# A change to a kernel

A Trainium2 kernel in Tile for eight cores. Each change is traced through the code before it is run; then its result is given, and at the end why.

## The inputs

From the reference program:

~~~python
D_MODEL = 1024
BATCH = 1
SEQ = 512
DEPTH = 1
CHUNK = 64
N_META = 16
LEAD_PAD = CHUNK - N_META
A_HEADS = 16
A_KV_HEADS = 4
A_GROUP = A_HEADS // A_KV_HEADS
A_HEAD_DIM = 64
WINDOW = 128
WINDOW_CHUNKS = WINDOW // CHUNK
G_HEADS = 8
G_DK = 128
G_DV = 128
CONV_K = 4
FFN_HIDDEN = -(-8 * D_MODEL // (3 * 256)) * 256
ALPHA = (2 * DEPTH) ** 0.25
BETA_INIT = (8 * DEPTH) ** -0.25
A_Q = A_HEADS * A_HEAD_DIM
A_KV = A_KV_HEADS * A_HEAD_DIM
G_QK = G_HEADS * G_DK
G_VW = G_HEADS * G_DV
SPLITS = (A_Q, A_KV, A_KV, G_QK, G_QK, G_VW, G_VW, G_HEADS, G_HEADS, D_MODEL, D_MODEL)
SPLIT_IDX = [int(i) for i in np.cumsum(SPLITS)[:-1]]
PROJ_WIDTH = int(sum(SPLITS))
CONV_CH = 2 * G_QK + G_VW
kernel_name = "hybrid_swa_sink_gdn_gated_merge_deepnorm"
_drawn_inputs = setup_float32
def setup_float32(seed: int = 0) -> dict:
    key = jax.random.key(0)
    ks = jax.random.split(key, 24)
    f32 = jnp.float32
    def nrm(k, shape, scale):
        return jax.random.normal(k, shape, f32) * scale
    dt = jnp.exp(jax.random.uniform(ks[9], (DEPTH, G_HEADS), f32, math.log(1e-3), math.log(1e-1)))
    return {
        'x': nrm(ks[0], (BATCH, SEQ, D_MODEL), 1.0),
        'meta': nrm(ks[1], (N_META, D_MODEL), 1.0),
        'ln_in_g': 1.0 + nrm(ks[2], (D_MODEL,), 0.02),
        'ln_in_b': nrm(ks[3], (D_MODEL,), 0.02),
        'w_in': nrm(ks[4], (DEPTH, D_MODEL, PROJ_WIDTH), D_MODEL ** -0.5),
        'b_in': nrm(ks[5], (DEPTH, PROJ_WIDTH), 0.02),
        'attn_sinks': nrm(ks[6], (DEPTH, A_HEADS), 1.0),
        'conv_w': nrm(ks[7], (DEPTH, CONV_K, CONV_CH), CONV_K ** -0.5),
        'a_log': jnp.log(jax.random.uniform(ks[8], (DEPTH, G_HEADS), f32, 1.0, 16.0)),
        'dt_bias': dt + jnp.log(-jnp.expm1(-dt)),
        'gdn_norm_g': 1.0 + nrm(ks[10], (DEPTH, G_DV), 0.02),
        'w_branch_a': nrm(ks[11], (DEPTH, A_Q, D_MODEL), BETA_INIT * A_Q ** -0.5),
        'w_branch_b': nrm(ks[12], (DEPTH, G_VW, D_MODEL), BETA_INIT * G_VW ** -0.5),
        'w_out': nrm(ks[13], (DEPTH, D_MODEL, D_MODEL), BETA_INIT * D_MODEL ** -0.5),
        'b_out': nrm(ks[14], (DEPTH, D_MODEL), 0.02),
        'ln1_g': 1.0 + nrm(ks[15], (DEPTH, D_MODEL), 0.02),
        'ln1_b': nrm(ks[16], (DEPTH, D_MODEL), 0.02),
        'w_ffn_in': nrm(ks[17], (DEPTH, D_MODEL, 2 * FFN_HIDDEN), D_MODEL ** -0.5),
        'w_ffn_out': nrm(ks[18], (DEPTH, FFN_HIDDEN, D_MODEL), BETA_INIT * FFN_HIDDEN ** -0.5),
        'ln2_g': 1.0 + nrm(ks[19], (DEPTH, D_MODEL), 0.02),
        'ln2_b': nrm(ks[20], (DEPTH, D_MODEL), 0.02),
    }
def setup_float32(seed=0):
    import zlib
    import numpy as np
    out = dict(_drawn_inputs(seed))
    spreads = {}
    factors = {'meta': 4.492,
     'ln_in_b': 2.799,
     'b_in': 8.0,
     'attn_sinks': 200.0,
     'gdn_norm_g': 27.684,
     'b_out': 3.285,
     'ln1_g': 2.746,
     'ln1_b': 2.758,
     'ln2_g': 22.744,
     'ln2_b': 23.696,
     'w_branch_a': 5.884}
    for name, (base, spread) in spreads.items():
        noise = np.random.default_rng([zlib.crc32(name.encode()), seed]).standard_normal(out[name].shape)
        drawn = base * np.exp(spread * noise) if base else spread * noise
        out[name] = __import__('jax').numpy.asarray(drawn.astype(out[name].dtype))
    for name, factor in factors.items():
        out[name] = (out[name] * factor).astype(out[name].dtype)
    return out
def setup_inputs():
    return {k: jnp.asarray(v).astype(jnp.bfloat16) for k, v in setup_float32(0).items()}
~~~

## The kernel

This version passes the check below. Parts that the changes do not touch are left out, as marked.

~~~python
from concourse import mybir
import concourse.bass as bass
BF = mybir.dt.bfloat16
F32 = mybir.dt.float32
AF = mybir.ActivationFunctionType
ALU = mybir.AluOpType
AX = mybir.AxisListType
GROUPS = [list(range(8))]
ALL = ("core_a", "core_b", "hbm")
ALPHA = 2.0 ** 0.25
NEG = -1.0e30
TAGS = {"w_k": ("w2k", 7), "w_v": ("w2k", 7), "w_q": ("w2k", 7), "w_aq": ("w2k", 7), "w_ga": ("w2k", 7), "w_gb": ("w2k", 7), "w_z": ("w2k", 7),
        "Y": ("Y", 4), "TT": ("TT", 4), "Tn": ("Tn", 2), "sg": ("sg", 2),
        "kTth": ("th", 2), "vTth": ("th", 2), "qTth": ("th", 2),
        "wakd": ("a2k", 3), "Qb": ("a2k", 3), "Pe": ("a2k", 3), "Pn": ("a2k", 3), "PT": ("a2k", 3),
        "tg": ("f2k", 2), "xc": ("f2k", 2),
        "w_branch_a": ("w16k", 1), "part": ("w16k", 1), "tmpA": ("t1", 1)}
def input_shard_spec():
    return {"w_ffn_out": (None, ALL, None), "x": (None, ALL, None), "meta": (ALL, None), "attn_sinks": (None, ALL),
            "dt_bias": (None, ALL), "a_log": (None, ALL)}
class Timed:
    LAT = {"PE": 0.2, "ACT": 0.15, "DVE": 0.15, "POOL": 0.15}
    def __init__(self, eng, name, clk, cur):
        self.eng, self.name, self.clk, self.cur = eng, name, clk, cur
    def cost(self, op, a, k):
# ... lines 26 to 36 left out
        if self.name == "ACT":
            cols = sum(hasattr(k.get(x), "free_size") for x in ("bias", "scale"))
            return 0.085 + 0.00072 * n + 0.093 * cols + (0.075 if "accum_out" in k else 0.0)
        if self.name == "DVE":
            if op == "tensor_reduce":
                n = 432
            return 0.065 + (0.00104 if psum else 0.00055) * n
        if ALU.pow in a:
            return 0.35 + 0.158 * n
        return 0.14 + 0.0019 * n
    def __getattr__(self, op):
        f = getattr(self.eng, op)
        def call(*a, **k):
            r = f(*a, **k)
            start = max(self.clk[self.name], self.cur["ready"])
            self.clk[self.name] = start + self.cost(op, a, k)
            self.cur["fin"] = max(self.cur["fin"], self.clk[self.name] + self.LAT[self.name])
            return r
        return call
def kernel(tc, ins, outs):
    nc = tc.nc
    pid = nc.partition_id()
    with tc.sbuf_pool(name="sb", bufs=1) as sb, tc.psum_pool(name="ps", bufs=8) as psm, tc.manual_schedule():
        build(tc, nc, pid, ins, outs[0], sb, psm)
def build(tc, nc, pid, ins, out, sb, psm):
# ... lines 62 to 64 left out
    V, S, G, PE, LD = Timed(nc.vector, "DVE", clk, cur), Timed(nc.scalar, "ACT", clk, cur), Timed(nc.gpsimd, "POOL", clk, cur), Timed(nc.tensor, "PE", clk, cur), nc.sync
    uid = [0]
    def T(shape, dt=BF, name="t"):
        uid[0] += 1
        if name in TAGS:
            tag, n_ = TAGS[name]
            return sb.tile(shape, dt, name=f"{name}_{uid[0]}", tag=tag, bufs=n_)
        return sb.tile(shape, dt, name=f"{name}_{uid[0]}")
    def P(dt=F32, name="p"):
        uid[0] += 1
        return psm.tile([128, 512 if dt == F32 else 1024], dt, name=f"{name}_{uid[0]}", tag="bank")
    def mm(o, l, r, start=True, stop=True, **kw):
        return PE.matmul(o, l, r, start=start, stop=stop, **kw)
    def after(inst, on):
        tc.add_manual_dep(inst.ins, on.ins.name, mybir.DependencyInfo(mybir.DependencyClass.Sync, mybir.DependencyReason.DATA), reason="hold")
# ... lines 80 to 84 left out
    prc = [h[:].rearrange("p r f -> p (r f)")[:, 0:2048].rearrange("p (i c) -> p i c", i=2) for h in (hA, hB)]
    fin = h1T
    dsts = {"hA": hA[:], "hB": hB[:], "rya": rya[:], "rgt": rgt[:], "ybr": ybr[:]}
    flat = [h[:].rearrange("p r f -> p (r f)") for h in h1T]
    for e_ in range(2):
# ... lines 90 to 96 left out
    with tc.collective(replica_groups=GROUPS, shared_outs=list(dsts.values()), sems=len(dsts)) as cc:
        sem = dict(zip(dsts, cc.sems))
        def send(key, src, **pat):
            inc = cc.remote_dma_broadcast_einops(dsts[key], src, remote_sem=sem[key], **pat)
            cc.wait_inc(sem[key], inc, acquire=[dsts[key]])
        xa = T([66, 1024], name="xa")
        rl = T([16, 128], name="rl")
# ... lines 104 to 111 left out
        LD.dma_start(out=xa[0:64, :], in_=ins["x"][0, :, :])
        S.preload_act_table_set("natural_log_exp_and_others")
        S.dma_start(out=xa[64:66, :], in_=ins["meta"][:, :])
        S.dma_start(out=rl[0:8, :], in_=ins["ln_in_g"].rearrange("(k p) -> k p", p=128))
        S.dma_start(out=rl[8:16, :], in_=ins["ln_in_b"].rearrange("(k p) -> k p", p=128))
        S.dma_start(out=r1[:, 66:67], in_=ins["dt_bias"][:, :])
        S.dma_start(out=r1[:, 67:68], in_=ins["a_log"][:, :])
        ident = T([128, 128], BF, "ident")
        G.affine_select(ident[:], onesb[:], pattern=[[-1, 128]], compare_op=ALU.is_equal, fill=0.0, base=0, channel_multiplier=1)
        G.dma_start(out=ra[0:4, :], in_=b_in[0, 1536:1536 + 4096].rearrange("(k c) -> k c", c=1024)[:, bass.ds(pid * 128, 128)])
        G.dma_start(out=ra[4:16, :], in_=ins["conv_w"][0].rearrange("j (k c) -> j k c", c=1024)[:, :, bass.ds(pid * 128, 128)])
        G.dma_start(out=r1[:, 0:64], in_=b_in[0:1, bass.ds(kv * 64 + 1280, 64)])
        with nc.allow_non_contiguous_dma(reason="single values"):
            G.dma_start(out=r1[:, 64:66].unsqueeze(2), in_=b_in[0:1, 5632:5648].rearrange("o (a c) -> o a c", c=8)[:, :, bass.ds(pid, 1)])
        def wsrc(off, width):
            return w_in[0, :, bass.ds(off, width)].rearrange("(k p) c -> p k c", p=128)
        def wload(col0, name):
            t_ = T([128, 8, 128], name=name)
            return t_, LD.dma_start(out=t_[:], in_=wsrc(pid * 128 + col0, 128))
        w_k, _ = wload(2560, "w_k")
        wv2 = T([128, 8, 66], name="wv2")
        LD.dma_start(out=wv2[:, :, 0:64], in_=wsrc(kv * 64 + 1280, 64))
# ... lines 134 to 136 left out
        epsa = T([128, 1], F32, "epsa")
# ... lines 138 to 140 left out
        mhalf = T([128, 16], F32, "mhalf")
# ... lines 142 to 149 left out
        for n_ in "kvq":
            bufs[n_] = T([128, 531], name="cb" + n_)
            V.memset(bufs[n_][:, 0:3], 0.0)
        warm = P(name="warm")
        def spin(n, w=512):
            for _ in range(n):
                mm(warm[:, 0:w], wz[:, 0:128], wz[:, 0:w])
# ... lines 157 to 185 left out
        def H(k):
            return hv[k // 4][:, k % 4]
        def hall(k):
            return H(k)[:, :, 0:64]
        def hmeta(k):
            return H(k)[:, :, 64:66]
        def htok(k, r_):
            return H(k)[:, r_, 0:64]
        hmr = T([128, 8, 128], name="hmr")
        def hmr_copy():
            for kh in range(2):
                V.tensor_copy(hmr[:, 4 * kh:4 * kh + 4, :].rearrange("p k (c r m) -> p k c r m", c=8, m=2),
                              hv[kh][:, :, :, 64:66].unsqueeze(2).to_broadcast([128, 4, 8, 8, 2]))
# ... lines 199 to 212 left out
        U = T([128, 128], BF, "U")
        G.affine_select(U[:], onesb[:], pattern=[[1, 128]], compare_op=ALU.is_ge, fill=0.0, base=0, channel_multiplier=-1)
        SL = T([128, 128], BF, "SL")
# ... lines 216 to 218 left out
        def blockdiag(b, name):
            t_ = T([128, 128], BF, name)
            n = 128 // b
            G.affine_select(t_[:].rearrange("p (a b) -> p a b", b=b), onesb[:].rearrange("p (a b) -> p a b", b=b),
                            pattern=[[-b, n], [0, b]], compare_op=ALU.is_ge, fill=0.0, base=0, channel_multiplier=1)
            G.affine_select(t_[:].rearrange("p (a b) -> p a b", b=b), t_[:].rearrange("p (a b) -> p a b", b=b),
                            pattern=[[b, n], [0, b]], compare_op=ALU.is_ge, fill=0.0, base=b - 1, channel_multiplier=-1)
            return t_
        bd = {b: blockdiag(b, f"bd{b}") for b in (8, 16, 32, 64)}
        bd[128] = onesb
# ... lines 229 to 234 left out
        LD.dma_start(out=w_ak[:], in_=wsrc(kv * 64 + 1024, 64))
        LD.dma_start(out=rb[0:2, :], in_=b_in[0, 5648:5648 + 2048].rearrange("(k c) -> k c", c=1024)[:, bass.ds(pid * 128, 128)])
        LD.dma_start(out=rb[2:3, :], in_=b_in[0:1, bass.ds(pid * 128, 128)])
        LD.dma_start(out=rb[3:4, 0:64], in_=b_in[0:1, bass.ds(kv * 64 + 1024, 64)])
        LD.dma_start(out=rb[3:4, 64:128], in_=b_in[0:1, bass.ds(kv * 64 + 1024, 64)])
        LD.dma_start(out=rb[4:5, :], in_=ins["gdn_norm_g"][0:1, :])
        LD.dma_start(out=r1[:, 68:70], in_=ins["attn_sinks"][:, :])
        LD.dma_start(out=r1[:, 128:256], in_=b_in[0:1, bass.ds(pid * 128 + 4608, 128)])
        w_ga, _ = wload(5648, "w_ga")
        w_gb, _ = wload(6672, "w_gb")
        w_z, _ = wload(4608, "w_z")
        rw = T([1, 1024], name="rw")
        LD.dma_start(out=rw[:], in_=ins["b_out"][0:1, :])
        pieces = []
        def wfull(name):
            t_ = T([128, 8, 1024], name=name)
            for k in range(0, 8, 2):
                pieces.append(LD.dma_start(out=t_[:, k:k + 2, :], in_=ins[name][0, k * 128:(k + 2) * 128, :].rearrange("(k p) c -> p k c", p=128)))
            return t_
        Wa = wfull("w_branch_a")
# ... lines 255 to 258 left out
        for k in range(0, 8, 4):
            for w_, o_ in ((wfg, 0), (wfu, 2816)):
                pieces.append(LD.dma_start(out=w_[:, k:k + 4, :], in_=ins["w_ffn_in"][0, k * 128:(k + 4) * 128, bass.ds(pid * 352 + o_, 352)].rearrange("(k p) c -> p k c", p=128)))
        wfo = T([128, 3, 1024], name="wfo")
        pieces.append(LD.dma_start(out=wfo[:, 0:2, :], in_=ins["w_ffn_out"][0, 0:256, :].rearrange("(k p) c -> p k c", p=128)))
        pieces.append(LD.dma_start(out=wfo[0:96, 2, :], in_=ins["w_ffn_out"][0, 256:352, :]))
        for i in range(3, len(pieces)):
            after(pieces[i], pieces[i - 3])
        gb1 = T([128, 2, 512], name="gb1")
        gb2 = [T([128, 2, w_], name="gb2") for w_ in (256, 128)]
        rows_ = []
        for i_, n_ in enumerate(("g", "b")):
            for hf in range(2):
                rows_.append(LD.dma_start(out=gb1[hf * 64:(hf + 1) * 64, i_, :], in_=ins["ln1_" + n_][0, hf * 512:(hf + 1) * 512].partition_broadcast(64)))
            for g, w_ in enumerate((256, 128)):
                p_ = 128 * w_ // 1024
                for o_ in range(1024 // w_):
                    rows_.append(LD.dma_start(out=gb2[g][o_ * p_:(o_ + 1) * p_, i_, :], in_=ins["ln2_" + n_][0, o_ * w_:(o_ + 1) * w_].partition_broadcast(p_)))
        def half(k, s):
            return H(k)[:, 4 * s:4 * s + 4, :]
        pk2 = [P(name="pk") for _ in range(2)]
        def proj_k_part(s, ks):
            for k in ks:
                mm(pk2[s][:, 0:264], w_k[:, k, :], half(k, s), start=(k == 0), stop=(k == 7))
        for s in range(2):
            proj_k_part(s, range(4))
        pav = P(name="pav")
        pavv = pav[:, 0:330].rearrange("p (t c) -> p t c", c=66)
        for t in range(5):
# ... lines 288 to 293 left out
            mm(pavv[:, t, 65:66], onesb[0:1, :], r1[:, 66:67], start=False, stop=False)
            mm(pavv[:, t, :], onesb[0:1, :], r1[:, 0:66], start=False, stop=True)
        sh, sh_t, threads = {}, {}, []
        for e_ in clk:
            clk[e_] = 0.0
        free = [0.0] * 5
        KEEP = {"m": 0, "f": 1, "d": 2}
        PEN = {0: 0.0, 1: 0.05, 2: 0.1, 3: 0.15, 4: 0.2}
        due = {}
        def spawn(gen, prio, indep=False):
            th_ = dict(gen=gen, prio=prio, indep=indep, ready=cur["fin"], name=gen.__name__)
            r_ = next(gen)
            th_["eng"], th_["cond"] = (r_, None) if isinstance(r_, str) else r_
            threads.append(th_)
        def put(k_, v_=True):
            sh[k_] = v_
            cur["puts"].append(k_)
        def rel(b_, n=1):
            cur["rels"] += [b_] * n
        def B(b_, name, dt=F32):
            free.sort()
            free.pop(0)
            return P(dt, name)
        def got(*keys, bank=None, n=1):
            def cond():
                if any(k_ not in sh_t for k_ in keys):
                    return None
                c_ = max([sh_t[k_] for k_ in keys] + [0.0])
                if bank is not None:
                    if len(free) < n + KEEP[bank]:
                        return None
                    c_ = max(c_, sorted(free)[n - 1])
                return c_
            return cond
        def run():
            while threads:
# ... lines 330 to 358 left out
                else:
                    th_["eng"], th_["cond"] = (r_, None) if isinstance(r_, str) else r_
        def on_act():
            return max(clk["ACT"], cur["ready"]) <= max(clk["DVE"], cur["ready"])
        def cpa(o_, i_):
            (cps if on_act() else cpv)(o_, i_)
        def bc4(c_):
            return c_.unsqueeze(2).to_broadcast([128, 4, 128])
        def r4(p_):
            return p_[:, 0:512].rearrange("p (t c) -> p t c", t=4)
        def tl(a, t):
            return a[:, 16 + t * 128:16 + (t + 1) * 128]
        def evac_half(n_, s, ps, bcol, on_act):
            src = ps[:, 0:264].rearrange("p (r t) -> p r t", t=66)
            d_ = bufs[n_][:, 19 + 256 * s:19 + 256 * (s + 1)].rearrange("p (r t) -> p r t", t=64)
            m_ = bufs[n_][:, 3 + 8 * s:11 + 8 * s].rearrange("p (r t) -> p r t", t=2)
            if on_act:
                S.activation(d_, src[:, :, 0:64], AF.Identity, bias=bcol)
                S.activation(m_, src[:, :, 64:66], AF.Identity, bias=bcol)
            else:
                V.tensor_scalar(d_, src[:, :, 0:64], bcol, None, ALU.add)
                V.tensor_scalar(m_, src[:, :, 64:66], bcol, None, ALU.add)
        def proj_k():
            for s in range(2):
                yield "PE"
                proj_k_part(s, range(4, 8))
                put(f"k{s}", pk2[s])
        def conv_silu(n_, jc, out_, b_, prio):
            th = T([128, 528], name=out_ + "th")
            o_ = T([128, 528], name=out_)
            fin_ = cur["fin"]
            for s in range(2):
                spawn(conv_half(n_, jc, out_, b_, s, th, o_), prio)
                threads[-1]["ready"] = fin_
            sh[out_ + "_"] = o_
            yield "DVE", got(out_ + "0", out_ + "1")
            put(out_, o_)
        def conv_half(n_, jc, out_, b_, s, th, o_):
            c_ = slice(264 * s, 264 * s + 264)
            yield "PE", got(bank=b_)
            p_ = B("f", "pc")
            for j in range(4):
                mm(p_[:, 0:264], dg[:, j * 3 + jc, :], bufs[n_][:, 264 * s + j:264 * s + j + 264], start=(j == 0), stop=(j == 3))
            yield "ACT", got("tbl")
            S.activation(th[:, c_], p_[:, 0:264], AF.Tanh, scale=0.5)
            yield "DVE"
            V.scalar_tensor_tensor(o_[:, c_], th[:, c_], 1.0, p_[:, 0:264], ALU.add, ALU.mult)
            rel("f")
            put(f"{out_}{s}")
        def gbcast(mask, p_):
            for t in range(4):
                sl = slice(t * 128, (t + 1) * 128)
                for i in range(2):
                    mm(p_[:, sl], lah[:, i, t:t + 1].to_broadcast([128, 128]), U[:], start=(i == 0), stop=False)
                mm(p_[:, sl], ident[:], mask[:], start=False)
# ... lines 414 to 477 left out
        def decay_T():
            yield "PE", got("Dm1", bank="f")
            pET = B("f", "pET", BF)
            for t in range(4):
                PE.transpose(pET[:, t * 128:(t + 1) * 128], Dm[:, t, :], ident[:])
            yield "DVE"
            V.tensor_tensor(DmT[:], r4(pET), ident[:].unsqueeze(1).to_broadcast([128, 4, 128]), ALU.add)
            rel("f")
            put("DmT")
# ... lines 487 to 501 left out
        def keys_k():
# ... lines 503 to 535 left out
            NM = T([16, 1, 16], name="NM")
# ... lines 537 to 542 left out
        def k_norm(ve):
            yield "POOL"
            r = T([128, 5], F32, "r")
            G.tensor_tensor(r[:], ve[:], mhalf[:, 0:5], ALU.pow)
            put("r")
            yield "DVE"
            V.scalar_tensor_tensor(cV, beta, 0.5, r[:], ALU.mult, ALU.mult)
            put("cV")
        VK = T([128, 4, 256], name="VK")
# ... lines 552 to 588 left out
        AT = T([128, 4, 128], name="AT")
# ... lines 590 to 636 left out
        def dense_full(names, who="dense_full"):
            for n_, w, t_ in names:
                due[who] = t_
                yield "PE", got("wakd" if n_ == "ak" else "cb", bank="d")
                p_ = B("d", "p" + n_)
                for k in range(8):
                    if k:
                        due[who] = t_ + k * 0.5
                        yield "PE"
                    mm(p_[:], w[:, k, :], hall(k), start=(k == 0), stop=(k == 7))
                put(n_, p_)
# ... lines 648 to 654 left out
        def pool_early():
            yield "POOL"
            for b in (8, 16, 32, 64):
                offm[b] = T([128, 128], BF, f"off{b}")
                G.tensor_tensor(offm[b][:], bd[2 * b][:], bd[b][:], ALU.subtract)
            put("offs")
            yield "POOL"
            G.tensor_copy(wakd[:].rearrange("p k (r c) -> p k r c", r=2), w_ak[:].unsqueeze(2).to_broadcast([128, 8, 2, 64]))
            put("wakd")
            yield "POOL"
            G.memset(Qb[:].rearrange("p a b c -> p (a b c)"), 0.0)
            put("Qb0")
        def scale_row():
            yield "POOL", got("Vw")
            G.tensor_scalar(rw[:], rw[:], 1.0 / ALPHA, None, ALU.mult)
            put("rwscaled")
# ... lines 671 to 683 left out
        def meta_keys():
            yield "PE", got("wakd", "cb", bank="f")
            pakm = B("f", "pakm")
            for k in range(8):
                mm(pakm[:, 0:16], wakd[:, k, :], hmeta(k), start=(k == 0), stop=(k == 7))
            mm(pakm[:, 16:18], onesb[0:1, :], r1[:, 68:70])
            yield "DVE"
            V.tensor_scalar(akT[:, 0:16], pakm[:, 0:16], cb[:, 3:4], None, ALU.add)
            for hh in range(2):
                V.tensor_copy(snk[hh * 64:(hh + 1) * 64, :], pakm[hh * 64:(hh + 1) * 64, 16 + hh:17 + hh])
            rel("f")
            put("akm")
# ... lines 696 to 770 left out
        def branch(n_, W_, recv, gi):
            for h_ in range(2):
                yield "PE", got(bank="f")
                pb_ = B("f", "pb" + n_)
                for c_ in range(4):
                    if c_:
                        yield "PE"
                    ct = 4 * h_ + c_
                    for k in range(8):
                        mm(pb_[:, c_ * 64:(c_ + 1) * 64], W_[:, k, ct * 128:(ct + 1) * 128], recv[:, k, :], start=(k == 0), stop=(k == 7))
                spawn(gated(n_, h_, pb_, gi), 0)
                threads[-1]["ready"] = cur["fin"]
        def gated(n_, h_, pb_, gi):
            yield "DVE", got("rgt")
            hs_ = slice(4 * h_, 4 * h_ + 4)
            m_ = T([128, 4, 64], F32, "m" + n_)
            V.tensor_tensor(m_[:], pb_[:, 0:256].rearrange("p (a c) -> p a c", c=64), rgt[:, hs_, gi * 64:(gi + 1) * 64], ALU.mult)
            rel("f")
            other = mpart.get(h_)
            if other is None:
                mpart[h_] = m_
            else:
                V.tensor_tensor(mg[:, hs_, :], m_[:], other[:], ALU.add)
                put(f"mg{h_}")
        pmx = {}
        def residual(e_):
            yield "PE", got("rwscaled", "ybn1" if e_ else "mq0", bank="f")
            pmx[e_] = B("f", "pmx")
            for hf in range(2):
                rr_ = slice(hf * 64, (hf + 1) * 64)
                mm(pmx[e_][rr_, 0:256], onesb[0:1, 0:64], rw[:, hf * 512 + e_ * 256:hf * 512 + (e_ + 1) * 256], stop=False)
                for j in range(2):
                    mm(pmx[e_][rr_, j * 128:(j + 1) * 128], hs[hf][:, 2 * e_ + j, 0:64], ident[:], start=False, stop=False)
        def gate_z():
            yield "ACT", got("z", "cb", "tbl")
            pz = sh["z"]
            tz, zb, zs = (T([128, 512], name=x) for x in ("tz", "zb", "zs"))
            S.activation(tz[:], pz[:], AF.Tanh, bias=hb[:, 3:4], scale=0.5)
            yield "DVE"
            V.tensor_scalar(zb[:], pz[:], hb[:, 4:5], hb[:, 5:6], ALU.mult, ALU.add)
            rel("d")
            yield "DVE"
            V.scalar_tensor_tensor(zs[:], tz[:], 1.0, zb[:], ALU.add, ALU.mult)
            put("zs", zs)
        def gates():
            for gi, n_ in enumerate(("ga", "gb")):
                yield "ACT", got(n_, "cb", "tbl")
                tg = T([128, 512], F32, "tg")
                S.activation(tg[:], sh[n_][:], AF.Tanh, bias=hb[:, gi:gi + 1], scale=0.5)
                rel("d")
                yield "POOL"
                G.tensor_scalar(sgt[:, :, gi, :], tg[:].rearrange("p (s c) -> p s c", c=64), 0.5 / ALPHA, 0.5 / ALPHA, ALU.mult, ALU.add)
            send("rgt", sgt[:].rearrange("p s a c -> p s (a c)"), rearrange="R p S f -> S p R f")
            cur["fin"] += 1.2
            put("rgt")
        offm = {}
        def off_blocks(key, R, n, NT):
            b = 8
            while b < R:
                yield "POOL", got("offs")
                o_ = T([R, n, R], name=f"offT{b}")
                G.tensor_tensor(o_[:], NT[:], offm[b][0:R, 0:R].unsqueeze(1).to_broadcast([R, n, R]), ALU.mult)
                put(f"off{key}_{b}", o_)
                b *= 2
        def inverse(key, R, n, Nn, lead):
            I_ = ident[0:R, 0:R]
            W_ = n * R
            cp0, cp1 = (cpv, cps) if lead else (cps, cpv)
            e0 = "DVE"
            def bc(m_):
                return m_[0:R, 0:R].unsqueeze(1).to_broadcast([R, n, R])
            def v3(p_):
                return p_[0:R, 0:W_].rearrange("p (n c) -> p n c", n=n)
            def cols():
                return [(i, slice(i * R, (i + 1) * R)) for i in range(n)]
            def two():
                return B("m", "pi"), B("m", "pi")
# ... lines 848 to 878 left out
            Y, TT = T([R, n, R], name="Y"), T([R, n, R], name="TT")
# ... lines 880 to 883 left out
            while True:
# ... lines 885 to 894 left out
                if not last:
# ... lines 896 to 899 left out
                    TT = TT2
# ... lines 901 to 911 left out
                Y = T([R, n, R], name="Y")
# ... lines 913 to 940 left out
        def scan():
# ... lines 942 to 955 left out
            for t in range(4):
# ... lines 957 to 964 left out
                spawn(outputs(t), 1 if t < 3 else 0)
                threads[-1]["ready"] = cur["fin"]
                if t < 3:
                    yield "DVE"
                    S2 = T([128, 128], name="S")
                    V.scalar_tensor_tensor(S2[:], St[:], eg[:, 2, t:t + 1], pS[:, 0:128], ALU.mult, ALU.add)
                    St = S2
                    rel("m")
        def outputs(t):
# ... lines 974 to 976 left out
            ve_ = T([128, 1], F32, "ve2")
            V.scalar_tensor_tensor(ve_[:], oss[:, t:t + 1], 1.0 / 128, eqc[:, t:t + 1], ALU.mult, ALU.add)
            yield "POOL"
            fr = T([128, 1], F32, "fr")
            G.tensor_tensor(fr[:], ve_[:], mhalf[:, 0:1], ALU.pow)
            yield "DVE"
            V.tensor_scalar(ybn[:, t, :], pos[t][:, 0:128], fr[:], None, ALU.mult)
            rel("m")
            put(f"ybn{t}")
        amod = T([128, 16], BF, "amod")
        sel = T([128, 2, 32], BF, "sel")
        am64, am32 = T([128, 64], F32, "am64"), T([128, 32], F32, "am32")
        am16 = T([128, 16], F32, "am16")
        pair2, diff2, pair4, pair8 = (T([128, 128], F32, x) for x in ("pair2", "diff2", "pair4", "pair8"))
        def tail_consts():
            yield "DVE", got("uw3")
            V.tensor_reduce(amod[:], ident[:].rearrange("p (r a) -> p a r", a=16), axis=AX.X, op=ALU.max)
            V.memset(sel[:], 0.0)
            for i in range(2):
                V.tensor_copy(sel[:, i, i * 16:(i + 1) * 16], amod[:])
            yield "DVE"
            V.tensor_reduce(am64[:], ident[:].rearrange("p (r a) -> p a r", a=64), axis=AX.X, op=ALU.max)
            V.tensor_scalar(pair2[:].rearrange("p (r a) -> p r a", a=64), am64[:].unsqueeze(1).to_broadcast([128, 2, 64]), 0.5, None, ALU.mult)
            yield "DVE"
            V.tensor_scalar(diff2[0:64, :], pair2[0:64, :], 1.0, None, ALU.mult)
            V.tensor_scalar(diff2[64:128, :], pair2[64:128, :], -1.0, None, ALU.mult)
            yield "DVE"
            V.tensor_copy(am16[:], amod[:])
            V.tensor_scalar(pair8[:].rearrange("p (r a) -> p r a", a=16), am16[:].unsqueeze(1).to_broadcast([128, 8, 16]), 0.125, None, ALU.mult)
            yield "DVE"
            V.tensor_reduce(am32[:], ident[:].rearrange("p (r a) -> p a r", a=32), axis=AX.X, op=ALU.max)
            V.tensor_scalar(pair4[:].rearrange("p (r a) -> p r a", a=32), am32[:].unsqueeze(1).to_broadcast([128, 4, 32]), 0.25, None, ALU.mult)
        ybs = T([128, 8, 64], name="ybs")
        def merge_yb():
            yield "PE", got("ybn0", bank="f")
            pyb = B("f", "pyb", BF)
            for t in range(4):
                if t:
                    yield "PE", got(f"ybn{t}")
                PE.transpose(pyb[:, t * 128:(t + 1) * 128], ybn[:, t, :], ident[:])
            yield "DVE", got("zs")
            V.tensor_tensor(ybs[:].rearrange("p s c -> p (s c)"), pyb[:, 0:512], sh["zs"][:], ALU.mult)
            rel("f")
            send("ybr", ybs[:], rearrange="R p S f -> S p R f")
            cur["fin"] += 1.2
            spawn(branch("b", Wb, ybr, 1), 1)
        cur.update(ready=0.0, fin=0.0)
        spawn(decay(), 0)
        spawn(proj_k(), 0, indep=True)
        spawn(keys_k(), 0)
        spawn(tail_consts(), 4)
        spawn(dense(), 3, indep=True)
        spawn(dense_full((("z", w_z, 28.0), ("ga", w_ga, 32.0), ("gb", w_gb, 35.0))), 4, indep=True)
        spawn(pool_early(), 0)
        spawn(v_nat(), 1)
# ... lines 1032 to 1043 left out
        spawn(merge_yb(), 0)
        for e_ in range(2):
            spawn(residual(e_), 3)
        run()
        S.preload_act_table_set("natural_log_exp_and_others")
        for e_ in range(2):
            for k in range(8):
                for hf in range(2):
                    mm(pmx[e_][hf * 64:(hf + 1) * 64, 0:256], mg[:, k, :], Wo[:, k, hf * 512 + e_ * 256:hf * 512 + (e_ + 1) * 256], start=False, stop=(k == 7))
        warm = P(name="warm2")
        st1 = T([128, 2, 6], F32, "st1")
        for e_ in range(2):
            V.bn_stats(st1[:, e_, :], pmx[e_][:, 0:256])
        e1 = T([128, 2], F32, "e1")
        V.bn_aggr(e1[:], st1[:])
        pm1 = P(name="pm1")
        spin(6, 128)
        mm(pm1[:, 0:2], pair2[:], e1[:])
        mm(pm1[:, 2:3], diff2[:], e1[:, 0:1])
        ms1 = T([128, 3], F32, "ms1")
        V.tensor_copy(ms1[:], pm1[:, 0:3])
        rr1 = T([128, 3], F32, "rr1")
        V.scalar_tensor_tensor(rr1[:, 0:1], ms1[:, 2:3], ms1[:, 2:3], ms1[:, 1:2], ALU.mult, ALU.add)
        S.activation(rr1[:, 1:2], rr1[:, 0:1], AF.Ln, bias=epsa[:])
        S.activation(rr1[:, 2:3], rr1[:, 1:2], AF.Exp, scale=-0.5)
        S.preload_act_table_set("silu_and_others")
        xc = [T([128, 256], F32, "xc") for _ in range(2)]
        for e_ in range(2):
            V.scalar_tensor_tensor(xc[e_][:], pmx[e_][:, 0:256], ms1[:, 0:1], gb1[:, 0, e_ * 256:(e_ + 1) * 256], ALU.subtract, ALU.mult)
        spin(16, 128)
        xn1 = T([128, 512], BF, "xn1")
        ph = [P(BF, "ph") for _ in range(2)]
        h1s = [T([128, 8, 32], name="h1s") for _ in range(2)]
        for e_ in range(2):
            V.scalar_tensor_tensor(xn1[:, e_ * 256:(e_ + 1) * 256], xc[e_][:], rr1[:, 2:3], gb1[:, 1, e_ * 256:(e_ + 1) * 256], ALU.mult, ALU.add)
            for j in range(2):
                PE.transpose(ph[e_][:, j * 128:(j + 1) * 128], xn1[:, (2 * e_ + j) * 128:(2 * e_ + j + 1) * 128], ident[:])
        def kk(k):
            return ((k % 4) // 2) * 4 + (k // 4) * 2 + k % 2
        for g in range(2):
            for e_ in range(2):
                src = ph[e_][:, 0:256].rearrange("p (j h t) -> p h j t", j=2, h=2)[:, :, :, g * 32:(g + 1) * 32]
                V.tensor_copy(h1s[g][:, 4 * e_:4 * e_ + 4, :].rearrange("p (h j) t -> p h j t", h=2), src)
                if g == 0:
                    send(f"h10{e_}", h1s[0][:, 4 * e_:4 * e_ + 4, :].rearrange("p k t -> p (k t)"), repeat="R p f -> S p R f")
        send("h11", h1s[1][:].rearrange("p k t -> p (k t)"), repeat="R p f -> S p R f")
        spin(20, 128)
        hz = T([128, 2, 8, 32], name="hz")
        G.memset(hz[:].rearrange("p i k t -> p (i k t)"), 0.0)
        for k in range(8):
            b_ = k % 2
            G.tensor_copy(hz[:, :, k, b_ * 16:(b_ + 1) * 16], h1s[1][:, kk(k), :].rearrange("p (i t) -> p i t", i=2))
        def ln_comb(src, pairm, on_act, between):
            st_ = T([128, 6], F32, "sth")
            V.bn_stats(st_[:], src)
            e_ = T([128, 2], F32, "e")
            V.bn_aggr(e_[:], st_[:])
            V.scalar_tensor_tensor(e_[:, 1:2], e_[:, 0:1], e_[:, 0:1], e_[:, 1:2], ALU.mult, ALU.add)
            pm_ = P(name="pmh")
            mm(pm_[:, 0:2], pairm[:], e_[:])
            ms = T([128, 2], F32, "ms")
            V.tensor_copy(ms[:], pm_[:, 0:2])
            rr = T([128, 3], F32, "rr")
            V.scalar_tensor_tensor(rr[:, 0:1], ms[:, 0:1], ms[:, 0:1], ms[:, 1:2], ALU.mult, ALU.subtract)
            if on_act:
                S.activation(rr[:, 1:2], rr[:, 0:1], AF.Ln, bias=epsa[:], scale=-1.0)
                S.activation(rr[:, 2:3], rr[:, 1:2], AF.Exp, scale=-0.5)
            else:
                V.tensor_scalar(rr[:, 1:2], rr[:, 0:1], -1.0, 1e-5 / ALPHA ** 2, ALU.mult, ALU.add)
                G.tensor_tensor(rr[:, 2:3], rr[:, 1:2], mhalf[:, 0:1], ALU.pow)
            between(ms[:, 0:1])
            return rr[:, 2:3]
        act = [T([128, 3, 256], name="act") for _ in range(2)]
        part_ = T([128, 2, 2, 1024], name="part")
        part = [part_[:, g] for g in range(2)]
        h1v = {}
        for k in range(8):
            h1v[0, k] = flat[0][:, (kk(k) // 4) * 1024:(kk(k) // 4 + 1) * 1024].rearrange("p (r k i a) -> p k i r a", r=8, k=4, i=2)[:, kk(k) % 4]
            h1v[1, k] = flat[1].rearrange("p (r k i a) -> p k i r a", r=8, k=8, i=2)[:, kk(k)]
        order = sorted(range(8), key=kk)
        def ffn_in(g, f):
            R = 128 if f < 2 else 96
            fs = slice(f * 128, f * 128 + R)
            pgg, puu = P(name="pgg"), P(name="puu")
            for n_, k in enumerate(order):
                mm(pgg[0:R, 0:256], wfg[:, k, fs], h1v[g, k], start=(n_ == 0), stop=(n_ == 7))
            sg = T([128, 256], F32, "sg")
            S.activation(sg[0:R, :], pgg[0:R, 0:256], AF.Silu)
            for n_, k in enumerate(order):
                mm(puu[0:R, 0:256], wfu[:, k, fs], h1v[g, k], start=(n_ == 0), stop=(n_ == 7))
            V.tensor_tensor(act[g][0:R, f, :], puu[0:R, 0:256], sg[0:R, :], ALU.mult)
        def ffn_out(g, i):
            for hf in range(2):
                p_ = P(name="pf")
                for f in range(3):
                    R = 128 if f < 2 else 96
                    mm(p_[:], act[g][0:R, f, i * 128:(i + 1) * 128], wfo[0:R, f, hf * 512:(hf + 1) * 512], start=(f == 0), stop=(f == 2))
                d_ = part[g][:, i, hf * 512:(hf + 1) * 512]
                if hf:
                    V.tensor_scalar(d_, p_[:], 1.0 / ALPHA, None, ALU.mult)
                else:
                    S.activation(d_, p_[:], AF.Copy, scale=1.0 / ALPHA)
            if g:
                send(f"pr1{i}", part[1][:, i], rearrange="R (S a) c -> S (R a) c")
            elif i:
                send("pr0", part[0].rearrange("p i c -> p (i c)"), rearrange="R (S a) c -> S (R a) c")
        def finish_a():
            pfin = P(name="pfin")
            for q in range(4):
                qs = slice(q * 32, (q + 1) * 32)
                for j in range(2):
                    mm(pfin[qs, j * 128:(j + 1) * 128], h1s[0][:, kk(2 * q + j), :], ident[:], start=(j == 0), stop=False, tile_position=(0, q * 32))
            for i in range(2):
                for q in range(4):
                    mm(pfin[q * 32:(q + 1) * 32, 0:256], sel[:, i, :], prc[0][:, i, q * 256:(q + 1) * 256], start=False, stop=(i == 1), tile_position=(0, q * 32))
            norm("fi0", pfin, 256, pair4, False)
        def res_b(i):
            pfin = P(name="pfin")
            for q in range(4):
                for b_ in range(2):
                    mm(pfin[q * 32:(q + 1) * 32, 0:128], hz[:, i, 2 * q + b_, :], ident[:], start=(b_ == 0), stop=False, tile_position=(0, q * 32))
            return pfin
        def finish_b(i, pfin, on_act):
            for b_ in range(2):
                for q in range(4):
                    mm(pfin[q * 32:(q + 1) * 32, 0:128], sel[:, b_, :], prc[1][:, i, (2 * q + b_) * 128:(2 * q + b_ + 1) * 128], start=False, stop=(b_ == 1), tile_position=(0, q * 32))
            norm(f"fi1{i}", pfin, 128, pair8, on_act)
        def norm(key, pfin, w_, pairm, on_act):
            gb = gb2[0 if w_ == 256 else 1]
            y = T([128, w_], F32, "y")
            rstd = ln_comb(pfin[:, 0:w_], pairm, on_act, lambda m_: V.scalar_tensor_tensor(y[:], pfin[:, 0:w_], m_, gb[:, 0, :], ALU.subtract, ALU.mult))
            yb_ = T([128, w_], BF, "yb_")
            V.scalar_tensor_tensor(yb_[:], y[:], rstd, gb[:, 1, :], ALU.mult, ALU.add)
            send(key, yb_[:], repeat="R p f -> S p R f")
        for f in range(3):
            ffn_in(0, f)
        ffn_in(1, 0)
        ffn_out(0, 0)
        ffn_out(0, 1)
        ffn_in(1, 1)
        ffn_in(1, 2)
        finish_a()
        ffn_out(1, 0)
        ffn_out(1, 1)
        S.preload_act_table_set("natural_log_exp_and_others")
        pb0, pb1 = res_b(0), res_b(1)
        finish_b(0, pb0, True)
        finish_b(1, pb1, True)
        for q in range(4):
            (nc.sync if q % 2 else nc.scalar).dma_start(
                out=out[0].rearrange("(r g t) (q c) -> g q t r c", r=8, g=2, q=4)[0, q],
                in_=fin[0][q * 32:(q + 1) * 32, :, :])
        for i in range(2):
            for o_ in range(8):
                (nc.sync if o_ % 2 else nc.scalar).dma_start(
                    out=out[0].rearrange("(r g i t) (o c) -> g i o t r c", r=8, g=2, i=2, o=8)[1, i, o_],
                    in_=dsts[f"fi1{i}"][o_ * 16:(o_ + 1) * 16])
~~~

## The check

Each version is built for the chip and then run in the instruction-level simulator with its race detector on. The run must end, and the outputs must be finite and agree with the reference within bounds. A version can fail by a data race, a semaphore race, a deadlock, NaN or inf, wrong values, a read of memory that it has not written, or a refusal by the build. The simulator fills memory that was never written with NaN and refuses most reads of bytes that still belong to an earlier tile. Tile gives a tile its slot at its first write; tiles of one tag take their slots in the order in which the code first writes them, while other ready work may be reordered; a deadlock over slots is found when the kernel is built. The race detector takes semaphore waits and drains, with what follows from them, as order. Queue order serves between TensorE's matmuls and transposes, except in the row-tile case below; on another engine it does not order a compute instruction's write after an earlier compute instruction's read, whatever the distance. It also counts as data races, when nothing orders them, two engines on one PSUM bank and 32-partition quadrant, reads included; two matmuls from different row tiles of one tiling mode into one bank and quadrant; and two Pool instructions in which different Q7 cores both read or both write the same 16 partitions, the cores being counted from each operand's start partition. A wait on an engine's compute instruction covers its earlier compute instructions. Most reads of SBUF or PSUM bytes last written under another tensor's name are refused, padding included.

## Change 1, to the kernel above

~~~diff
--- before.py
+++ after.py
@@ -13,7 +13,7 @@
         "Y": ("Y", 4), "TT": ("TT", 4), "Tn": ("Tn", 2), "sg": ("sg", 2),
         "kTth": ("th", 2), "vTth": ("th", 2), "qTth": ("th", 2),
         "wakd": ("a2k", 3), "Qb": ("a2k", 3), "Pe": ("a2k", 3), "Pn": ("a2k", 3), "PT": ("a2k", 3),
-        "tg": ("f2k", 2), "xc": ("f2k", 2),
+        "tg": ("f2k", 2), "xc": ("f2k", 2), "y": ("f2k", 2),
         "w_branch_a": ("w16k", 1), "part": ("w16k", 1), "tmpA": ("t1", 1)}
 def input_shard_spec():
     return {"w_ffn_out": (None, ALL, None), "x": (None, ALL, None), "meta": (ALL, None), "attn_sinks": (None, ALL),
@@ -270,10 +270,9 @@
         for i_, n_ in enumerate(("g", "b")):
             for hf in range(2):
                 rows_.append(LD.dma_start(out=gb1[hf * 64:(hf + 1) * 64, i_, :], in_=ins["ln1_" + n_][0, hf * 512:(hf + 1) * 512].partition_broadcast(64)))
-            for g, w_ in enumerate((256, 128)):
-                p_ = 128 * w_ // 1024
-                for o_ in range(1024 // w_):
-                    rows_.append(LD.dma_start(out=gb2[g][o_ * p_:(o_ + 1) * p_, i_, :], in_=ins["ln2_" + n_][0, o_ * w_:(o_ + 1) * w_].partition_broadcast(p_)))
+            for o_ in range(4):
+                rows_.append(LD.dma_start(out=gb2[0][o_ * 32:(o_ + 1) * 32, i_, :], in_=ins["ln2_" + n_][0, o_ * 256:(o_ + 1) * 256].partition_broadcast(32)))
+            rows_.append(LD.dma_start(out=gb2[1][:, i_, :], in_=ins["ln2_" + n_][0].rearrange("(o c) -> o c", c=128).unsqueeze(0).to_broadcast([16, 8, 128])))
         def half(k, s):
             return H(k)[:, 4 * s:4 * s + 4, :]
         pk2 = [P(name="pk") for _ in range(2)]
@@ -986,7 +985,7 @@
         amod = T([128, 16], BF, "amod")
         sel = T([128, 2, 32], BF, "sel")
         am64, am32 = T([128, 64], F32, "am64"), T([128, 32], F32, "am32")
-        am16 = T([128, 16], F32, "am16")
+        sel8 = T([128, 8, 128], BF, "sel8")
         pair2, diff2, pair4, pair8 = (T([128, 128], F32, x) for x in ("pair2", "diff2", "pair4", "pair8"))
         def tail_consts():
             yield "DVE", got("uw3")
@@ -1001,8 +1000,7 @@
             V.tensor_scalar(diff2[0:64, :], pair2[0:64, :], 1.0, None, ALU.mult)
             V.tensor_scalar(diff2[64:128, :], pair2[64:128, :], -1.0, None, ALU.mult)
             yield "DVE"
-            V.tensor_copy(am16[:], amod[:])
-            V.tensor_scalar(pair8[:].rearrange("p (r a) -> p r a", a=16), am16[:].unsqueeze(1).to_broadcast([128, 8, 16]), 0.125, None, ALU.mult)
+            V.tensor_scalar(pair8[:], bd[8][:], 0.125, None, ALU.mult)
             yield "DVE"
             V.tensor_reduce(am32[:], ident[:].rearrange("p (r a) -> p a r", a=32), axis=AX.X, op=ALU.max)
             V.tensor_scalar(pair4[:].rearrange("p (r a) -> p r a", a=32), am32[:].unsqueeze(1).to_broadcast([128, 4, 32]), 0.25, None, ALU.mult)
@@ -1060,8 +1058,7 @@
         spin(6, 128)
         mm(pm1[:, 0:2], pair2[:], e1[:])
         mm(pm1[:, 2:3], diff2[:], e1[:, 0:1])
-        ms1 = T([128, 3], F32, "ms1")
-        V.tensor_copy(ms1[:], pm1[:, 0:3])
+        ms1 = pm1
         rr1 = T([128, 3], F32, "rr1")
         V.scalar_tensor_tensor(rr1[:, 0:1], ms1[:, 2:3], ms1[:, 2:3], ms1[:, 1:2], ALU.mult, ALU.add)
         S.activation(rr1[:, 1:2], rr1[:, 0:1], AF.Ln, bias=epsa[:])
@@ -1088,31 +1085,11 @@
                     send(f"h10{e_}", h1s[0][:, 4 * e_:4 * e_ + 4, :].rearrange("p k t -> p (k t)"), repeat="R p f -> S p R f")
         send("h11", h1s[1][:].rearrange("p k t -> p (k t)"), repeat="R p f -> S p R f")
         spin(20, 128)
-        hz = T([128, 2, 8, 32], name="hz")
-        G.memset(hz[:].rearrange("p i k t -> p (i k t)"), 0.0)
+        h1t = T([128, 2, 16, 8], name="h1t")
+        G.memset(sel8[:].rearrange("p o f -> p (o f)"), 0.0)
         for k in range(8):
-            b_ = k % 2
-            G.tensor_copy(hz[:, :, k, b_ * 16:(b_ + 1) * 16], h1s[1][:, kk(k), :].rearrange("p (i t) -> p i t", i=2))
-        def ln_comb(src, pairm, on_act, between):
-            st_ = T([128, 6], F32, "sth")
-            V.bn_stats(st_[:], src)
-            e_ = T([128, 2], F32, "e")
-            V.bn_aggr(e_[:], st_[:])
-            V.scalar_tensor_tensor(e_[:, 1:2], e_[:, 0:1], e_[:, 0:1], e_[:, 1:2], ALU.mult, ALU.add)
-            pm_ = P(name="pmh")
-            mm(pm_[:, 0:2], pairm[:], e_[:])
-            ms = T([128, 2], F32, "ms")
-            V.tensor_copy(ms[:], pm_[:, 0:2])
-            rr = T([128, 3], F32, "rr")
-            V.scalar_tensor_tensor(rr[:, 0:1], ms[:, 0:1], ms[:, 0:1], ms[:, 1:2], ALU.mult, ALU.subtract)
-            if on_act:
-                S.activation(rr[:, 1:2], rr[:, 0:1], AF.Ln, bias=epsa[:], scale=-1.0)
-                S.activation(rr[:, 2:3], rr[:, 1:2], AF.Exp, scale=-0.5)
-            else:
-                V.tensor_scalar(rr[:, 1:2], rr[:, 0:1], -1.0, 1e-5 / ALPHA ** 2, ALU.mult, ALU.add)
-                G.tensor_tensor(rr[:, 2:3], rr[:, 1:2], mhalf[:, 0:1], ALU.pow)
-            between(ms[:, 0:1])
-            return rr[:, 2:3]
+            G.tensor_copy(h1t[:, :, :, k], h1s[1][:, kk(k), :].rearrange("p (i t) -> p i t", i=2))
+            G.tensor_copy(sel8[:, k, :].rearrange("p (t o) -> p t o", o=8)[:, :, k], amod[:])
         act = [T([128, 3, 256], name="act") for _ in range(2)]
         part_ = T([128, 2, 2, 1024], name="part")
         part = [part_[:, g] for g in range(2)]
@@ -1147,34 +1124,49 @@
                 send(f"pr1{i}", part[1][:, i], rearrange="R (S a) c -> S (R a) c")
             elif i:
                 send("pr0", part[0].rearrange("p i c -> p (i c)"), rearrange="R (S a) c -> S (R a) c")
-        def finish_a():
+        def res_a():
             pfin = P(name="pfin")
             for q in range(4):
                 qs = slice(q * 32, (q + 1) * 32)
                 for j in range(2):
                     mm(pfin[qs, j * 128:(j + 1) * 128], h1s[0][:, kk(2 * q + j), :], ident[:], start=(j == 0), stop=False, tile_position=(0, q * 32))
+            return pfin
+        def sum_a(pfin):
             for i in range(2):
                 for q in range(4):
                     mm(pfin[q * 32:(q + 1) * 32, 0:256], sel[:, i, :], prc[0][:, i, q * 256:(q + 1) * 256], start=False, stop=(i == 1), tile_position=(0, q * 32))
-            norm("fi0", pfin, 256, pair4, False)
         def res_b(i):
             pfin = P(name="pfin")
-            for q in range(4):
-                for b_ in range(2):
-                    mm(pfin[q * 32:(q + 1) * 32, 0:128], hz[:, i, 2 * q + b_, :], ident[:], start=(b_ == 0), stop=False, tile_position=(0, q * 32))
+            mm(pfin[:, 0:128], h1t[:, i].rearrange("p t k -> p (t k)"), ident[:], stop=False)
             return pfin
-        def finish_b(i, pfin, on_act):
-            for b_ in range(2):
-                for q in range(4):
-                    mm(pfin[q * 32:(q + 1) * 32, 0:128], sel[:, b_, :], prc[1][:, i, (2 * q + b_) * 128:(2 * q + b_ + 1) * 128], start=False, stop=(b_ == 1), tile_position=(0, q * 32))
-            norm(f"fi1{i}", pfin, 128, pair8, on_act)
+        def sum_b(i, pfin):
+            for o_ in range(8):
+                mm(pfin[:, 0:128], sel8[:, o_, :], prc[1][:, i, o_ * 128:(o_ + 1) * 128], start=False, stop=(o_ == 7))
         def norm(key, pfin, w_, pairm, on_act):
+            src = pfin[:, 0:w_]
             gb = gb2[0 if w_ == 256 else 1]
+            st_ = T([128, 6], F32, "sth")
+            V.bn_stats(st_[:], src)
+            e_ = T([128, 2], F32, "e")
+            V.bn_aggr(e_[:], st_[:])
+            V.scalar_tensor_tensor(e_[:, 1:2], e_[:, 0:1], e_[:, 0:1], e_[:, 1:2], ALU.mult, ALU.add)
+            pm_ = P(name="pmh")
+            mm(pm_[:, 0:2], pairm[:], e_[:])
+            yield
+            rr = T([128, 3], F32, "rr")
+            V.scalar_tensor_tensor(rr[:, 0:1], pm_[:, 0:1], pm_[:, 0:1], pm_[:, 1:2], ALU.mult, ALU.subtract)
+            if on_act:
+                S.activation(rr[:, 1:2], rr[:, 0:1], AF.Ln, bias=epsa[:], scale=-1.0)
+                S.activation(rr[:, 2:3], rr[:, 1:2], AF.Exp, scale=-0.5)
+            else:
+                V.tensor_scalar(rr[:, 1:2], rr[:, 0:1], -1.0, 1e-5 / ALPHA ** 2, ALU.mult, ALU.add)
+                G.tensor_tensor(rr[:, 2:3], rr[:, 1:2], mhalf[:, 0:1], ALU.pow)
             y = T([128, w_], F32, "y")
-            rstd = ln_comb(pfin[:, 0:w_], pairm, on_act, lambda m_: V.scalar_tensor_tensor(y[:], pfin[:, 0:w_], m_, gb[:, 0, :], ALU.subtract, ALU.mult))
+            V.scalar_tensor_tensor(y[:], src, pm_[:, 0:1], gb[:, 0, :], ALU.subtract, ALU.mult)
+            yield
             yb_ = T([128, w_], BF, "yb_")
-            V.scalar_tensor_tensor(yb_[:], y[:], rstd, gb[:, 1, :], ALU.mult, ALU.add)
-            send(key, yb_[:], repeat="R p f -> S p R f")
+            V.scalar_tensor_tensor(yb_[:], y[:], rr[:, 2:3], gb[:, 1, :], ALU.mult, ALU.add)
+            yield lambda: send(key, yb_[:], repeat="R p f -> S p R f")
         for f in range(3):
             ffn_in(0, f)
         ffn_in(1, 0)
@@ -1182,19 +1174,31 @@
         ffn_out(0, 1)
         ffn_in(1, 1)
         ffn_in(1, 2)
-        finish_a()
+        pa_ = res_a()
+        sum_a(pa_)
+        na = norm("fi0", pa_, 256, pair4, False)
+        next(na)
         ffn_out(1, 0)
+        next(na)
+        send_a = next(na)
         ffn_out(1, 1)
+        send_a()
         S.preload_act_table_set("natural_log_exp_and_others")
-        pb0, pb1 = res_b(0), res_b(1)
-        finish_b(0, pb0, True)
-        finish_b(1, pb1, True)
+        pb_ = [res_b(i) for i in range(2)]
+        warm = P(name="warm3")
+        spin(12, 128)
+        sum_b(0, pb_[0])
+        n0 = norm("fi10", pb_[0], 128, pair8, True)
+        next(n0)
+        spin(8, 128)
+        next(n0)
+        sum_b(1, pb_[1])
+        n1 = norm("fi11", pb_[1], 128, pair8, True)
+        next(n1)
+        next(n0)()
+        next(n1)
+        next(n1)()
         for q in range(4):
-            (nc.sync if q % 2 else nc.scalar).dma_start(
-                out=out[0].rearrange("(r g t) (q c) -> g q t r c", r=8, g=2, q=4)[0, q],
-                in_=fin[0][q * 32:(q + 1) * 32, :, :])
+            LD.dma_start(out=out[0].rearrange("(r g t) (q c) -> g q t r c", r=8, g=2, q=4)[0, q], in_=fin[0][q * 32:(q + 1) * 32, :, :])
         for i in range(2):
-            for o_ in range(8):
-                (nc.sync if o_ % 2 else nc.scalar).dma_start(
-                    out=out[0].rearrange("(r g i t) (o c) -> g i o t r c", r=8, g=2, i=2, o=8)[1, i, o_],
-                    in_=dsts[f"fi1{i}"][o_ * 16:(o_ + 1) * 16])
+            (LD if i else nc.scalar).dma_start(out=out[0].rearrange("(r g i t) (o c) -> g i t o r c", r=8, g=2, i=2, o=8)[1, i].rearrange("t o r c -> (t o) r c"), in_=dsts[f"fi1{i}"])
~~~

### Trace

1. Hunks in order.
 - TAGS: `y` joins tag `f2k` (2 slots, shared with `tg`, `xc`).
 - `gb2[1]` rows: eight DMAs per row become one, source [16, 8, 128] with a zero step, into [128, 128].
 - `am16` goes; `sel8` [128, 8, 128] BF is added.
 - `pair8` comes from `bd[8]` instead of `am16`.
 - `ms1 = pm1`: the SBUF copy of the first norm's statistics goes, and PSUM is read directly.
 - `hz` becomes `h1t` [128, 2, 16, 8]; `sel8` is filled on Pool; `ln_comb` goes.
 - `finish_a` splits into `res_a` and `sum_a`; `res_b` and `sum_b` use full-width matmuls.
 - `norm` becomes a generator that reads `pm_` (PSUM) directly.
 - The tail order changes, with `warm3` and deferred sends; output DMAs go from eight per i to one.

2. Tag `f2k`. Slots are 2 KiB (`tg` is 512 fp32). First writes in order: tg, tg, xc0, xc1, y(fi0), y(fi10), y(fi11). y(fi0) needs xc0 finished, whose reader is `xn1`, long before. y(fi11) needs y(fi0) released, whose last reader is the `yb_` instruction at the third `next(na)`, traced before `n1` begins. No later tile is needed by an earlier one, so there is no slot cycle.

3. `gb2[1]` and partition order. Element (t, o, c) goes to partition t*8+o: partition 0 gets columns 0:128, partition 9 (t=1, o=1) gets 128:256, and 127 gets 896:1024. Can the shapes differ? The untouched `ra[4:16, :]` load has out [12, 128] and in [4, 3, 128], so flat matching is accepted by this builder. Only the source repeats, and every destination element is named once.

4. Layout of the second half. `h1t[:, i]` flattens as (t k), so `res_b` gives output partition t*8+k the chunk k of token t. For `sel8`, amod[p, a] is 1 where p%16 == a; `sel8[p, o, t*8+o]` is amod[p, t], and the rest is zero. With o=0, output partition t*8 gets the sum over p%16==t of columns 0:128; with o=7, partition t*8+7 gets columns 896:1024. Other partitions add zero. `pair8` is 0.125 on blocks of 8, which is the eight o of one token. All agree with `gb2[1]`. The `out` view "(t o) r c" merges because o has step 128 and t has step 1024 = 8*128; it is [128, 8, 128], matching `dsts`, formerly cut into o-blocks of 16 rows. Every user of the order moved together.

5. Pool writes. `G.memset(sel8...)` then eight strided copies into it, and eight into `h1t`. All start at partition 0 over 128 partitions, so each Q7 core keeps its own 16. `amod` was written by DVE in `tail_consts`, and `bd[8]` by the affine selects; Tile tracks both by name. `h1t` is filled entirely, 8 k × 2 × 16, before `res_b`. No unwritten bytes are read.

6. Generators. `norm` yields three times. `na`: next, ffn_out(1, 0), next, next (the lambda), ffn_out(1, 1), call. `n0`: next, next, then `next(n0)()`. `n1`: next, next, next and call. Nothing runs past the end. Rebinding `warm` is seen by `spin`, which closes over the local of `build`. The fi0 send now follows the pr1 sends; each key has its own semaphore, so the increments do not mix.

7. PSUM banks. At the first norm: pmx0, pmx1, warm2, pm1, ph0, ph1, six of eight. Late: pa_, its pmh and two `pf` at a time, then pb_0, pb_1, warm3, pmh0 and pmh1. Each `pf` has an earlier evacuation. Is there a cross-engine bank conflict in the direct reads? The spins write the warm bank, not pm1, and Tile orders matmul and DVE on one tile. `res_b` opens pfin with start over 128 columns and `sum_b` continues with start=False; no other group opens in that bank. This closes.

8. Are the operands of the direct PSUM reads legal? First norm: `V.scalar_tensor_tensor(rr1[:, 0:1], ms1[:, 2:3], ms1[:, 2:3], ms1[:, 1:2], ALU.mult, ALU.add)` with `ms1 = pm1`, a bank from `P`. The order is in0, scalar, in1, as in the scan's `St[:], eg[:, 2, t:t + 1], pS[:, 0:128]`. So in0 = pm1[:, 2:3] and in1 = pm1[:, 1:2] are both tensor inputs from PSUM; the middle one is a pointer scalar. The Trainium skill's PSUM page states that a VectorE instruction may take at most one tensor input from PSUM, that pointer scalars do not count, and that the chip reads the second as zeros with no error. The removed `V.tensor_copy(ms1[:], pm1[:, 0:3])` was what put these in SBUF. No printed line puts a copy in its place.

9. The same in `norm`: `V.scalar_tensor_tensor(rr[:, 0:1], pm_[:, 0:1], pm_[:, 0:1], pm_[:, 1:2], ALU.mult, ALU.subtract)`: in0 and in1 are both in `pm_`, three times per run. The other new reads are legal: `xc` takes pmx as tensor, pm1 as pointer and gb1 in SBUF; `y` takes pfin, a pm_ pointer and gb in SBUF.

10. Consequence if it were let through with the chip's behaviour: the first norm's variance loses its mean-of-variances term, leaving diff² alone; the later ones become mean² − 0, and Ln of −mean² + eps can take a negative argument. So results would be wrong or NaN. Whether the build refuses the operand pair earlier is not shown by a printed line, but it is a static operand rule on two named PSUM tiles, of the kind a builder checks.

11. Weighing. Layouts, slots, banks and send order close. The one fault is step 8, present on every schedule and met as soon as the instruction is built, followed by step 9. A refusal of two PSUM tensor inputs is expected first; non-finite or wrong values are the alternative if the build is silent, and a pass would need both build and simulator to ignore the rule.

Verdict before the run: the build refuses it (chance of passing: 24 in 100).

### Result

The version was refused by the build.

~~~text
ValueError: I-1504: both tensor inputs of this Vector instruction are in PSUM, and the engine takes the second as zeros. Copy one of them to SBUF first
I-1504 was traced at kernel.py:63
~~~

## Trying a fix

Steps 8 and 9 found this fault. I-1504's "both tensor inputs" are `ms1[:, 2:3]` with `ms1[:, 1:2]`, or `pm_[:, 0:1]` with `pm_[:, 1:2]` in `norm`. Line 63 only calls `build`, so it singles out neither. Each place needs its in1 in SBUF.

~~~diff
--- before.py
+++ after.py
@@ -1061,5 +1061,6 @@
         ms1 = pm1
         rr1 = T([128, 3], F32, "rr1")
-        V.scalar_tensor_tensor(rr1[:, 0:1], ms1[:, 2:3], ms1[:, 2:3], ms1[:, 1:2], ALU.mult, ALU.add)
+        V.tensor_copy(rr1[:, 0:1], ms1[:, 1:2])
+        V.scalar_tensor_tensor(rr1[:, 0:1], ms1[:, 2:3], ms1[:, 2:3], rr1[:, 0:1], ALU.mult, ALU.add)
         S.activation(rr1[:, 1:2], rr1[:, 0:1], AF.Ln, bias=epsa[:])
         S.activation(rr1[:, 2:3], rr1[:, 1:2], AF.Exp, scale=-0.5)
@@ -1155,5 +1156,6 @@
             yield
             rr = T([128, 3], F32, "rr")
-            V.scalar_tensor_tensor(rr[:, 0:1], pm_[:, 0:1], pm_[:, 0:1], pm_[:, 1:2], ALU.mult, ALU.subtract)
+            V.tensor_copy(rr[:, 0:1], pm_[:, 1:2])
+            V.scalar_tensor_tensor(rr[:, 0:1], pm_[:, 0:1], pm_[:, 0:1], rr[:, 0:1], ALU.mult, ALU.subtract)
             if on_act:
                 S.activation(rr[:, 1:2], rr[:, 0:1], AF.Ln, bias=epsa[:], scale=-1.0)
~~~

Each patched operation keeps one tensor input in PSUM; the other comes from the column of `rr1` or `rr` just filled. Output and in1 coincide exactly, as the `e_[:, 1:2]` line already does, and Tile orders the copy before the read. No tile or bank is added. What remains is a second fault that the refusal hid, such as the merged `gb2[1]` load or the output view; both agree in layout, so a pass is likely. Chance of passing: 84 in 100.

The patched version passed the check.

The run confirms that the patch cures the fault: each instruction keeps one tensor input in PSUM. It was not run on a chip. It gives up part of the change, since one column per norm is copied out again. The printed code does not bear out "Line 63 only calls `build`": there that call is line 60, and line 63 is among the left-out 62 to 64. Neither line shows which of the two instructions the message means. "Each place needs its in1 in SBUF" is too narrow: either tensor input would do.

## Why change 1 failed

The rule stands in the message and in the Trainium skill's page on PSUM: at most one tensor input of a VectorE instruction may be in PSUM, and pointer scalars do not count. Before the change, the copies into `ms1` and `ms` put these inputs in SBUF.

The build refuses this version, so no program exists and nothing reaches a chip.

The trace in hindsight. The forecast before the first run was right. Step 8 decided it, by sorting the sources into two tensors and one pointer scalar; step 9 found the second place, which the patched version changes as well. Step 9's "three times per run" holds: `norm` is called for fi0, fi10 and fi11. Step 10 left open whether the build itself refuses the pair; the message settles that it does. Step 3 inferred from the `ra[4:16, :]` load that the builder matches shapes flat; the patched version keeps the new `gb2[1]` line, so the build and the simulator accept it. The wrong values that step 10 describes were not run.

To carry over. When a change drops a copy out of PSUM and lets Vector instructions read the bank directly, sort each instruction's sources into tensors and pointer scalars: no more than one tensor may be in PSUM.
